# A change to a kernel

A Trainium2 kernel in Tile. Each change is traced through the code before it is run; then its result is given, and at the end why.

## The inputs

From the reference program:

~~~python
D_MODEL = 1024
BATCH = 1
SEQ = 1024
DEPTH = 1
GRID_W = 64
CTX_LEN = 256
A_HEADS = 4
A_DK = 128
A_DV = 128
A_KW = A_HEADS * A_DK
A_VW = A_HEADS * A_DV
A_CHUNK = 16
B_WIDTH = 1024
B_HEADDIM = 64
B_HEADS = B_WIDTH // B_HEADDIM
B_GROUPS = 4
B_HPG = B_HEADS // B_GROUPS
B_STATE = 128
B_CONV = 5
B_CONV_CH = B_WIDTH + 2 * B_GROUPS * B_STATE
B_CHUNK = 128
IN_SIZES = (A_KW, A_KW, A_KW, A_VW, A_VW, B_WIDTH, B_CONV_CH, B_HEADS, B_HEADS, D_MODEL, D_MODEL)
IN_COLS = sum(IN_SIZES)
IN_SPLITS = tuple(int(s) for s in np.cumsum(IN_SIZES)[:-1])
DN_ALPHA = (2 * DEPTH) ** 0.25
DN_BETA = (8 * DEPTH) ** -0.25
LN_EPS = 1e-5
RMS_EPS = 1e-6
F_FLOOR = 1e-30
kernel_name = "hybrid_hgrn2_ssd_prefix_dit"
_first_inputs = setup_inputs
_narrow_inputs = setup_inputs
~~~

The reference program's inputs, by name, type and shape:

~~~text
x: float32 [1, 1024, 1024]
c: float32 [1, 1024]
ctx: float32 [1, 256, 1024]
c_ctx: float32 [1024]
w_mod: float32 [1, 1024, 3072]
b_mod: float32 [1, 3072]
w_in: float32 [1, 1024, 7712]
a_lb_logits: float32 [2, 1, 512]
a_norm_w: float32 [1, 128]
b_conv_w: float32 [1, 5, 2048]
b_conv_b: float32 [1, 2048]
b_dt_bias: float32 [1, 2, 16]
b_a_log: float32 [1, 2, 16]
b_d: float32 [1, 16]
b_norm_w: float32 [1, 1024]
w_proj_a: float32 [1, 512, 1024]
w_proj_b: float32 [1, 1024, 1024]
w_out: float32 [1, 1024, 1024]
ln_g: float32 [1, 1024]
ln_b: float32 [1, 1024]
~~~

## The kernel

This version passes the check below. Parts that the changes do not touch are left out, as marked.

~~~python
import numpy as np
import concourse.bass as bass
from concourse import mybir
P = 128
D = 1024
KT = D // P
L = 1024
LC = 256
NT = L // P
NTC = LC // P
NTA = NT + NTC
ROW = 64
DN_ALPHA = 2.0 ** 0.25
LN_EPS = 1e-5
RMS_EPS = 1e-6
F_FLOOR = 1e-30
AH = 4
BH = 16
BG = 4
HPG = 4
O_Q, O_FF, O_FB, O_I, O_G, O_Z, O_X, O_DT, O_GA, O_GB = (
    0, 512, 1024, 1536, 2048, 2560, 3584, 5632, 5664, 6688)
LEVELS = (1, 2, 4, 8, 16, 32, 64)
AHEAD = 600
AHEAD = 600
AHEAD = 600
F32 = mybir.dt.float32
F32R = mybir.dt.float32r
U8 = mybir.dt.uint8
AF = mybir.ActivationFunctionType
ALU = mybir.AluOpType
PSUM = bass.MemoryType.PSUM
DRAM = bass.MemoryType.DRAM
C_ID, C_LE, C_GE, C_ONE, C_SEL, C_TOT = 0, 128, 256, 384, 512, 576
def constants():
    r = np.arange(P)
    cols = [np.eye(P), r[:, None] <= r[None, :], r[:, None] >= r[None, :], np.ones((P, P)),
            np.tile(np.eye(NT).reshape(1, -1), (P, 1))]
    x = r[:, None] ^ r[None, :]
    masks = [(x >= h) & (x < 2 * h) for h in LEVELS]
    return (np.concatenate([np.asarray(a, np.float32) for a in cols], axis=1),
            np.concatenate(masks, axis=1).astype(np.float32))
def sub(t, base, dims):
    return bass.AP(t.tensor, t.offset + base, [list(t.ap[0])] + [list(d) for d in dims])
def hybrid(tc, x, c, ctx, c_ctx, w_mod, b_mod, w_in, lb_logits, a_norm_w, conv_w, conv_b, dt_bias,
           a_log, b_d, b_norm_w, w_pa, w_pb, w_o, ln_g, ln_b, consts, masks, out):
    from contextlib import ExitStack
    nc = tc.nc
    V, S, T, G = nc.vector, nc.scalar, nc.tensor, nc.gpsimd
    x2, ctx2 = x[0], ctx[0]
    w_in3 = w_in[0].rearrange("(k p) c -> p k c", p=P)
# ... lines 52 to 55 left out
    def pool(st, name, bufs=1, **kw):
        return st.enter_context(tc.tile_pool(name=name, bufs=bufs, **kw))
    with root:
        cp = pool(root, "const")
        wp = pool(root, "wstream", 2)
# ... lines 61 to 63 left out
        def pj(name):
            return ps.tile([P, 512], F32, tag="pj", bufs=3, name=name)
        def sc(name):
            return ps.tile([P, 512], F32, tag="sc", bufs=5, name=name)
        def h4(name, dtype=F32, shape=(P, L)):
            return hp.tile(list(shape), dtype, tag="h4", bufs=20, name=name)
        def ahead(n=AHEAD):
            return tc.high_priority(offset=n)
        cst = cp.tile([P, C_TOT], F32, name="cst")
        nc.sync.dma_start(cst, consts)
        ident = cst[:, C_ID:C_ID + P]
        m_le = cst[:, C_LE:C_LE + P]
        m_ge = cst[:, C_GE:C_GE + P]
        ones = cst[:, C_ONE:C_ONE + P]
        sel = lambda i: cst[:, C_SEL + i * NT:C_SEL + (i + 1) * NT]
        epsr = cp.tile([P, 1], F32, name="epsr")
        V.memset(epsr, RMS_EPS)
        epsl = cp.tile([P, 1], F32, name="epsl")
        V.memset(epsl, LN_EPS)
        ya_d = dp.tile([AH * P, L], F32, name="ya_d")
        yb_d = dp.tile([D, L], F32, name="yb_d")
        ga_d = dp.tile([D, L], F32, name="ga_d")
        gb_d = dp.tile([D, L], F32, name="gb_d")
        cum_d = dp.tile([2, BH, L], F32, name="cum_d")
        ecum_d = dp.tile([2, BH, L], F32, name="ecum_d")
        def split(raw, hi, lo):
            S.copy(hi, raw)
            V.tensor_tensor(lo, raw, hi, ALU.subtract)
        def load_w(src, kn, n, name):
            with ahead():
                raw = wp.tile([P, kn, n], F32, tag="wr", name=name + "r")
                hi = wp.tile([P, kn, n], F32R, tag="wh", name=name + "h")
                lo = wp.tile([P, kn, n], F32R, tag="wl", name=name + "l")
                nc.sync.dma_start(raw, src)
                split(raw, hi, lo)
            return hi, lo
        def mm3(dst, pairs, first=True, last=True):
            n = len(pairs)
            for i, ((ah, al), (bh, bl)) in enumerate(pairs):
                T.matmul(dst, ah, bh, start=(first and i == 0), stop=False)
                T.matmul(dst, al, bh, start=False, stop=False)
                T.matmul(dst, ah, bl, start=False, stop=(last and i == n - 1))
# ... lines 106 to 108 left out
        parts_l = [(0, 512), (512, 512)]
        parts_a = parts_l + [(L, LC)]
        def hsl(k, t0, n):
            if t0 < L:
                return hh[k][:, t0:t0 + n], hl[k][:, t0:t0 + n]
            return hc[k // 4][:, k % 4, :], hc[2 + k // 4][:, k % 4, :]
        def w_col(col, name):
            return load_w(w_in3[:, :, col:col + P], KT, P, name)
        def proj(col, parts, name, w=None):
            hi, lo = w or w_col(col, name)
            for t0, n in parts:
                acc = pj(f"{name}_{t0}")
                mm3(acc[:, :n], [((hi[:, k, :], lo[:, k, :]), hsl(k, t0, n)) for k in range(KT)])
                yield t0, n, acc[:, :n]
        with ExitStack() as st:
            sp = pool(st, "stage")
            nrow = 73
            rows = sp.tile([P, P], F32, name="rows")
# ... lines 127 to 134 left out
            rows2 = sp.tile([P, P], F32, name="rows2")
            S.dma_start(rows2[:80, :], conv_w[0].rearrange("t (b p) -> (t b) p", p=P))
            bd8 = sp.tile([8, 2], F32, name="bd8")
            S.dma_start(bd8, b_d[0].rearrange("(j i) -> j i", i=2))
            bdr = sp.tile([8, 2, 64], F32, name="bdr")
            V.tensor_copy(bdr, bd8[:].unsqueeze(2).broadcast_to([8, 2, 64]))
            wms, xs = {}, {}
            def load_mod(k):
                wms[k] = sp.tile([P, KT, 2, P], F32, tag="wm", bufs=3, name=f"wm{k}")
                for s_ in range(2):
                    nc.sync.dma_start(wms[k][:, :, s_, :], w_mod3[:, :, s_, k * P:(k + 1) * P])
            def load_x(src, i, n):
                for j in range(n):
                    xt = sp.tile([P, D], F32, name=f"xt{i + j}")
                    r = (i + j) % NT
                    nc.sync.dma_start(xt, src[r * P:(r + 1) * P, :])
                    xs[i + j] = xt
            load_mod(0)
            load_x(x2, 0, 4)
            w_ff = w_col(O_FF, "f00")
            load_mod(1)
            w_fb = w_col(O_FB, "f10")
            load_x(x2, 4, 4)
            load_mod(2)
            load_x(ctx2, 8, 2)
            par = cp.tile([P, 176], F32, name="par")
            tp = sc("tp")
            T.transpose(tp[:, :nrow], rows[:nrow, :], ident[:nrow, :nrow])
# ... lines 163 to 172 left out
            cact = cp.tile([P, 16], F32, name="cact")
# ... lines 174 to 177 left out
            modc = cp.tile([P, 2, KT, 2], F32, name="modc")
            for k in range(KT):
# ... lines 180 to 185 left out
                mrow = sp.tile([2, 256], F32, tag="mrow", bufs=2, name=f"mrow{k}")
# ... lines 187 to 192 left out
                for t0, n in parts_a:
# ... lines 194 to 197 left out
                    hm = sp.tile([P, 512], F32, tag="hm", bufs=3, name=f"hm{t0}_{k}")
# ... lines 199 to 206 left out
            sm = sp.tile([P, 8], F32, name="sm")
            mx = sp.tile([P, 8], F32, name="mx")
            lbc = cp.tile([P, 8], F32, name="lbc")
            oml = cp.tile([P, 8], F32, name="oml")
# ... lines 211 to 221 left out
        NQ = 2 * NTA * BH
        DT = tp_.tile([P, 2, NTA, BH], F32, name="DT")
        NCU = tp_.tile([P, 2, NTA, BH], F32, name="NCU")
        WU = tp_.tile([P, 2, NTA, BH], F32, name="WU")
        DEC = tp_.tile([P, 2, NTA, BH], F32, name="DEC")
        gst = ExitStack()
        gp = pool(gst, "gla")
        mk8 = gp.tile([P, len(LEVELS) * P], U8, name="mk8")
        mk = gp.tile([P, L], F32, tag="KX", bufs=2, name="mk")[:, :len(LEVELS) * P]
        nc.sync.dma_start(mk, masks)
        V.tensor_copy(mk8, mk)
        NA = NTA * P
        def gt(tag, bufs, shape, name):
            return gp.tile([P] + list(shape), F32, tag=tag, bufs=bufs, name=name)
        def a_proj(h, pre=None):
            u = {}
            Tt = gt("T", 2, [2, NA], f"T{h}")
            for d, o in ((0, O_FF), (1, O_FB)):
                if pre is None:
                    gen = proj(o + h * P, parts_a, f"f{d}{h}")
                else:
                    gen = [(t0, n, pre[1][d, t0][:, :n]) for t0, n in parts_l]
                    gen += list(proj(0, parts_a[2:], f"f{d}{h}", w=pre[0][d]))
                for t0, n, acc in gen:
                    with ahead():
                        S.activation(Tt[:, d, t0:t0 + n], acc, AF.Sigmoid)
                V.tensor_scalar(Tt[:, d, :], Tt[:, d, :], oml[:, d * 4 + h:d * 4 + h + 1],
                                lbc[:, d * 4 + h:d * 4 + h + 1], ALU.mult, ALU.add)
            u["T"] = Tt
            vt = gt("vt", 2, [NTA, P], f"vt{h}")
            for t0, n, acc in proj(O_I + h * P, parts_a, f"i{h}"):
                with ahead():
                    iT = gt("kt", 3, [512], f"iT{h}_{t0}")
                    S.copy(iT[:, :n], acc)
                tv = sc(f"tv{h}_{t0}")
                for i in range(n // P):
                    T.transpose(tv[:, i * P:(i + 1) * P], iT[:, i * P:(i + 1) * P], ident)
                S.copy(vt[:, t0 // P:(t0 + n) // P, :], tv[:, :n].rearrange("p (a b) -> p a b", b=P))
            u["v"] = vt
            q = gt("q", 2, [L], f"q{h}")
            for t0, n, acc in proj(O_Q + h * P, parts_l, f"q{h}"):
                with ahead():
                    S.copy(q[:, t0:t0 + n], acc)
            u["q"] = q
            return u
        def a_gate(h):
            gs = gt("ky", 2, [L], f"gs{h}")
            for t0, n, acc in proj(O_G + h * P, parts_l, f"g{h}"):
                with ahead():
                    S.activation(gs[:, t0:t0 + n], acc, AF.Silu)
            return gs
        def a_scan(h, u):
            Tt, vt, q = u["T"], u["v"], u["q"]
            K = gt("K", 1, [2, NA], f"K{h}")
            S.activation(K, Tt, AF.Identity, scale=-1.0, bias=1.0)
            V.tensor_scalar(Tt, Tt, F_FLOOR, None, ALU.max)
            Q = gt("Q", 1, [2, L], f"Q{h}")
            for d in range(2):
                V.tensor_tensor(Q[:, d, :], q, Tt[:, 1 - d, :L], ALU.mult)
            kk = gt("ky", 2, [L], f"kk{h}")
            V.tensor_tensor(kk, K[:, 0, :L], K[:, 1, :L], ALU.add)
            PT = gt("PT", 1, [L], f"PT{h}")
            for b in range(2):
                pd = sc(f"pd{h}_{b}")
                for i in range(4):
                    t = (b * 4 + i) * P
                    T.matmul(pd[:, i * P:(i + 1) * P], kk[:, t:t + P], q[:, t:t + P], start=True, stop=True)
                S.copy(PT[:, b * 512:(b + 1) * 512], pd)
            Ka, Qa, Ta = K[:], Q[:], Tt[:]
            for li, lv in enumerate(LEVELS):
                w = 2 * lv
                KX = gt("KX", 2, [L], f"KX{h}_{lv}")
# ... lines 294 to 307 left out
                V.tensor_tensor(qv, qv, sub(Ta, NA + lv, [[w, L // w], [-NA - lv, 2], [0, lv]]), ALU.mult)
                ta = sub(Ta, 0, [[NA, 2], [w, NA // w]])
                V.tensor_tensor(ta, ta, sub(Ta, lv, [[NA, 2], [w, NA // w]]), ALU.mult)
            Sa = gt("S", 1, [2, NT, P], f"S{h}")
            S0 = gt("S0", 1, [2, P], f"S0{h}")
            for d, order in ((0, (8, 9, 0, 1, 2, 3, 4, 5, 6)), (1, (9, 8, 7, 6, 5, 4, 3, 2, 1))):
                prev = None
                for b0 in range(0, 9, 4):
# ... lines 316 to 318 left out
                        T.transpose(tk[:, j * P:(j + 1) * P], K[:, d, i * P:(i + 1) * P], ident)
                    kt = gt("kt", 3, [512], f"kt{h}_{d}_{b0}")
                    S.copy(kt[:, :len(tiles) * P], tk[:, :len(tiles) * P])
                    ub = sc(f"ub{h}_{d}_{b0}")
                    for j, i in enumerate(tiles):
                        T.matmul(ub[:, j * P:(j + 1) * P], kt[:, j * P:(j + 1) * P], vt[:, i, :], start=True, stop=True)
                    for j, i in enumerate(tiles):
# ... lines 326 to 332 left out
                            nxt = Sa[:, d, dst, :]
                            V.scalar_tensor_tensor(nxt, prev, Tt[:, d, i * P:i * P + 1], uj, ALU.mult, ALU.add)
                        prev = nxt
            return PT, Sa, Q
        def rms_rows(ss, n, alloc, name):
            rs = cp.tile([NT, P], F32, tag="rs", bufs=1, name=f"rs_{name}")
            S.activation(rs, ss[:NT, :P], AF.Sqrt, scale=1.0 / n, bias=epsr[:NT, :])
            V.reciprocal(rs, rs)
            rd = dp.tile([NT, P], F32, name=f"rd_{name}")
            nc.sync.dma_start(rd, rs)
            rb = alloc(f"rb_{name}")
            nc.sync.dma_start(rb, bass.AP(rd.tensor, rd[:].offset, [[0, P], [1, L]]))
            return rb
        def a_out(h, u, PT, Sa, Q, gs):
            vt = u["v"]
            ss = sc(f"ss{h}")
            for b in range(2):
                po = sc(f"po{h}_{b}")
                for i in range(4):
                    t = b * 4 + i
                    o = po[:, i * P:(i + 1) * P]
                    T.matmul(o, vt[:, t, :], PT[:, t * P:(t + 1) * P], start=True, stop=False)
                    T.matmul(o, Sa[:, 0, t, :], Q[:, 1, t * P:(t + 1) * P], start=False, stop=False)
                    T.matmul(o, Sa[:, 1, t, :], Q[:, 0, t * P:(t + 1) * P], start=False, stop=True)
                osq = gt("kt", 3, [512], f"osq{h}_{b}")
                S.activation(osq, po, AF.Square)
                V.tensor_tensor(gs[:, b * 512:(b + 1) * 512], po, gs[:, b * 512:(b + 1) * 512], ALU.mult)
                for i in range(4):
                    t = b * 4 + i
                    T.matmul(ss[:NT, :P], sel(t), osq[:, i * P:(i + 1) * P], start=(t == 0), stop=(t == NT - 1))
            rb = rms_rows(ss, P, lambda n: gt("ky", 2, [L], n), f"a{h}")
            V.scalar_tensor_tensor(gs, gs, na_col, rb, ALU.mult, ALU.mult)
            nc.sync.dma_start(ya_d[h * P:(h + 1) * P, :], gs)
        def gate_proj(o, dst, b, alloc, name):
            for t0, n, acc in proj(o + b * P, parts_l, f"{name}{b}"):
                with ahead():
                    g = alloc(f"{name}{b}_{t0}")
                    S.activation(g, acc, AF.Sigmoid)
                    nc.sync.dma_start(dst[b * P:(b + 1) * P, t0:t0 + n], g)
        def time_steps():
            wd_r = wp.tile([P, KT, 32], F32, tag="wr", name="wd_r")
            nc.sync.dma_start(wd_r, w_in3[:, :, O_DT:O_DT + 32])
            wd = wp.tile([P, KT, 2, 32], F32R, tag="wh", name="wd")
            S.copy(wd[:, :, 0, :], wd_r)
            V.tensor_tensor(wd[:, :, 1, :], wd_r, wd[:, :, 0, :], ALU.subtract)
            dtp = gt("K", 1, [2, NA], "dtp")[:64, 0, :]
            for t0, n in parts_a:
                acc = pj(f"dt{t0}")
# ... lines 381 to 383 left out
                    T.matmul(acc[:64, :n], a, hi, start=(k == 0), stop=False)
                    T.matmul(acc[:64, :n], a, lo, start=False, stop=(k == KT - 1))
                S.copy(dtp[:, t0:t0 + n], acc[:64, :n])
            w1, w2 = gt("ky", 2, [L], "dtw1"), gt("ky", 2, [L], "dtw2")
            w3, w4 = gt("KX", 2, [L], "dtw3"), gt("KX", 2, [L], "dtw4")
            q4 = lambda a: a.rearrange("p (a b c) -> p a b c", a=2, b=NTA)
            dtf, e, sr = (w1[:, i * NQ:(i + 1) * NQ] for i in range(3))
# ... lines 391 to 398 left out
            for i in range(NTA):
                dst = ta[:, i * 64:(i + 1) * 64] if i < NT else tb[:, (i - NT) * 64:(i - NT + 1) * 64]
                T.transpose(dst, dtp[:, i * P:(i + 1) * P], ident[:64, :64])
            dtx = q4(dtf)
            for bank, i0, n in ((ta, 0, NT), (tb, NT, NTC)):
                half = lambda o: sub(bank[:], o, [[16, 2], [64, n], [1, BH]])
                S.copy(dtx[:, :, i0:i0 + n, :], half(0))
# ... lines 406 to 418 left out
            fl = lambda t: t[:].rearrange("p a b c -> p (a b c)")
            V.scalar_tensor_tensor(fl(DT), dtf, 0.0, ac, ALU.max, ALU.add)
            V.tensor_tensor(q4(daf), DT, bcast(an), ALU.mult)
            cu, to = sc("cu"), sc("to")
            N1 = NTA * BH
            T.matmul(cu[:, :N1], m_le, daf[:, :N1], start=True, stop=True)
            T.matmul(cu[:, N1:2 * N1], m_ge, daf[:, N1:], start=True, stop=True)
# ... lines 426 to 429 left out
            V.tensor_tensor(fl(WU), to[:, :NQ], CUf, ALU.subtract)
            S.activation(fl(WU), fl(WU), AF.Exp)
            V.tensor_tensor(fl(WU), fl(WU), fl(DT), ALU.mult)
            crow, erow = gt("Q", 1, [2, L], "crow")[:BH], gt("S", 1, [2, L], "erow")[:BH]
            for d in range(2):
                for b in range(2):
                    tr = sc(f"cr{d}{b}")
# ... lines 437 to 439 left out
                    S.activation(erow[:, d, b * 512:(b + 1) * 512], tr[:BH, :], AF.Exp)
            nc.sync.dma_start(cum_d[:].rearrange("d h t -> h d t"), crow)
            nc.sync.dma_start(ecum_d[:].rearrange("d h t -> h d t"), erow)
        u = a_proj(0, ((w_ff, w_fb), accs))
        time_steps()
        for h in range(AH):
            r = a_scan(h, u)
            gs = a_gate(h)
            a_out(h, u, *r, gs)
            if h + 1 < AH:
                u = a_proj(h + 1)
        for b in range(KT):
            gate_proj(O_GA, ga_d, b, lambda n: gt("kt", 3, [512], n), "ga")
        gst.close()
        sst = ExitStack()
        bp = pool(sst, "ssd")
        def bt_(tag, bufs, shape, name):
            return bp.tile([P] + list(shape), F32, tag=tag, bufs=bufs, name=name)
        def conv(acc, n, dst, blk, row, name):
            with ahead():
                raw = bt_("raw", 3, [512], f"rw{name}")
                S.copy(raw[:, :n], acc)
                S.activation(dst, acc, AF.Identity, scale=cw_col(2, blk), bias=cb_col(blk))
            d3 = dst.rearrange("p (a b) -> p a b", b=row)
            r3 = raw[:, :n].rearrange("p (a b) -> p a b", b=row)
            for t, o in ((0, -2), (1, -1), (3, 1), (4, 2)):
                a, z = max(0, -o), row - max(0, o)
                V.scalar_tensor_tensor(d3[:, :, a:z], r3[:, :, a + o:z + o], cw_col(t, blk), d3[:, :, a:z],
                                       ALU.mult, ALU.add)
            S.activation(dst, dst, AF.Silu)
        def b_proj(g):
            xc = bt_("xc", 2, [2, L], f"xc{g}")
            xcc = bt_("xcc", 1, [2, LC], f"xcc{g}")
            for j in range(2):
                blk = 2 * g + j
                for t0, n, acc in proj(O_X + blk * P, parts_a, f"x{blk}"):
                    dst = xc[:, j, t0:t0 + n] if t0 < L else xcc[:, j, :]
                    conv(acc, n, dst, blk, ROW if t0 < L else LC, f"x{blk}_{t0}")
            Bc = bt_("bc", 3, [L], f"B{g}")
            Bcc = bt_("bcc", 1, [LC], f"Bc{g}")
            for t0, n, acc in proj(O_X + D + g * P, parts_a, f"B{g}"):
                dst = Bc[:, t0:t0 + n] if t0 < L else Bcc[:]
                conv(acc, n, dst, 8 + g, ROW if t0 < L else LC, f"B{g}_{t0}")
            Cc = bt_("bc", 3, [L], f"C{g}")
            for t0, n, acc in proj(O_X + D + 512 + g * P, parts_l, f"C{g}"):
                conv(acc, n, Cc[:, t0:t0 + n], 12 + g, ROW, f"C{g}_{t0}")
            return dict(xc=xc, xcc=xcc, B=Bc, Bc=Bcc, C=Cc)
        def b_scan(g, u):
            xc, Bc, Cc = u["xc"], u["B"], u["C"]
            xt = bt_("xt", 1, [NT, 2 * P], f"xt{g}")
# ... lines 490 to 494 left out
                        src = xc[:, j, (i0 + i) * P:(i0 + i + 1) * P] if i0 < NT else u["xcc"][:, j, i * P:(i + 1) * P]
                        T.transpose(tx[:, i * 256 + j * P:i * 256 + (j + 1) * P], src, ident)
                S.copy(xt[:, i0:i0 + 2, :] if i0 < NT else xtc, tx[:].rearrange("p (a b) -> p a b", a=2))
            bt = bt_("ez", 4, [NT, P], f"bt{g}")
            btc = bt_("AM", 4, [NTC, P], f"btc{g}")
            for i0, n in ((8, 2), (0, 4), (4, 4)):
                tx = sc(f"bb{g}_{i0}")
                for i in range(n):
                    src = Bc[:, (i0 + i) * P:(i0 + i + 1) * P] if i0 < NT else u["Bc"][:, i * P:(i + 1) * P]
                    T.transpose(tx[:, i * P:(i + 1) * P], src, ident)
                S.copy(bt[:, i0:i0 + n, :] if i0 < NT else btc, tx[:, :n * P].rearrange("p (a b) -> p a b", a=n))
            x_tok = lambda i: xt[:, i, :] if i < NT else xtc[:, i - NT, :]
            b_tok = lambda i: bt[:, i, :] if i < NT else btc[:, i - NT, :]
            y = xc
            for j in range(2):
# ... lines 510 to 517 left out
                for dst, m in ((CBu, m_le), (CBl, m_ge)):
                    V.tensor_tensor(dst[:, b * 512:(b + 1) * 512].rearrange("p (a b) -> p a b", b=P), c3,
                                    m.unsqueeze(1).broadcast_to([P, 4, P]), ALU.mult)
            orders = ((8, 9, 0, 1, 2, 3, 4, 5, 6, 7), (9, 8, 7, 6, 5, 4, 3, 2, 1, 0))
            prev = [None, None]
            ed = [None, None]
            for pos in range(NTA):
                for d in range(2):
                    i = orders[d][pos]
                    if i < NT:
                        b = i // 4
                        if pos == 2 or pos == 6:
                            ed[d] = bt_("ez", 4, [2, 512], f"e{g}_{d}_{b}")
                            for j in range(2):
                                h0 = HPG * g + 2 * j
                                src = ecum_d[d, h0, b * 512:b * 512 + 512]
# ... lines 534 to 550 left out
                                    ALU.mult)
                    ub = sc(f"bu{g}_{d}_{i}")
                    T.matmul(ub[:, :256], b_tok(i), xw[:].rearrange("p a b -> p (a b)"), start=True, stop=True)
                    ns = bt_("st", 4, [256], f"st{g}_{d}_{i}")
                    if pos == 0:
                        S.copy(ns, ub[:, :256])
                    else:
                        for hq in range(HPG):
                            V.scalar_tensor_tensor(ns[:, hq * 64:(hq + 1) * 64], prev[d][:, hq * 64:(hq + 1) * 64],
                                                   DEC[:, d, i, HPG * g + hq:HPG * g + hq + 1],
                                                   ub[:, hq * 64:(hq + 1) * 64], ALU.mult, ALU.add)
                    prev[d] = ns
            for j in range(2):
                for b in range(2):
                    yi = sc(f"yi{g}_{j}_{b}")
                    for hd_ in range(2):
# ... lines 567 to 571 left out
                        A, M = bt_("AM", 4, [512], f"A{hd}_{b}"), bt_("AM", 4, [512], f"M{hd}_{b}")
# ... lines 573 to 580 left out
                                                   ALU.mult, ALU.add)
                        S.activation(A, A, AF.Exp)
                        V.tensor_tensor(M, M, A, ALU.mult)
                        for i in range(4):
                            t = b * 4 + i
                            T.matmul(yi[hd_ * 64:(hd_ + 1) * 64, i * P:(i + 1) * P], xt[:, t, hq * 64:(hq + 1) * 64],
                                     M[:, i * P:(i + 1) * P], start=True, stop=True)
                    ysl = y[:, j, b * 512:(b + 1) * 512]
                    V.tensor_tensor(ysl, ysl, yi, ALU.add)
            return y
        yb = {}
        def b_out(g, y):
            ss = sc(f"bss{g}")
            for j in range(2):
                blk = 2 * g + j
                zs = bt_("ez", 4, [L], f"z{blk}")
                for t0, n, acc in proj(O_Z + blk * P, parts_l, f"z{blk}"):
                    with ahead():
                        S.activation(zs[:, t0:t0 + n], acc, AF.Silu)
                V.tensor_tensor(y[:, j, :], y[:, j, :], zs, ALU.mult)
                for b in range(2):
                    sq = bt_("AM", 4, [512], f"sq{blk}_{b}")
                    S.activation(sq, y[:, j, b * 512:(b + 1) * 512], AF.Square)
                    for i in range(4):
                        t = b * 4 + i
                        T.matmul(ss[:NT, :P], sel(t), sq[:, i * P:(i + 1) * P], start=(j == 0 and t == 0),
                                 stop=(j == 1 and t == NT - 1))
            rb = rms_rows(ss, 2 * P, lambda n: bt_("ez", 4, [L], n), f"b{g}")
            for j in range(2):
                blk = 2 * g + j
                V.scalar_tensor_tensor(y[:, j, :], y[:, j, :], nb_col(blk), rb, ALU.mult, ALU.mult)
                if g + 1 < BG:
                    nc.sync.dma_start(yb_d[blk * P:(blk + 1) * P, :], y[:, j, :])
                else:
                    yb[blk] = (h4(f"ybh{blk}", F32R), h4(f"ybl{blk}", F32R))
                    split(y[:, j, :], *yb[blk])
        gb_alloc = lambda n: bt_("raw", 3, [512], n)
        gates = list(range(KT))
        u = b_proj(0)
        for g in range(BG):
            y = b_scan(g, u)
            b_out(g, y)
            if g + 1 < BG:
                u = b_proj(g + 1)
                gate_proj(O_GB, gb_d, gates.pop(0), gb_alloc, "gb")
        for b in gates:
            gate_proj(O_GB, gb_d, b, gb_alloc, "gb")
        pa3 = w_pa[0].rearrange("(k p) c -> p k c", p=P)
        pb3 = w_pb[0].rearrange("(k p) c -> p k c", p=P)
        def load_y(src, k, hi, lo, raw, name):
            nc.sync.dma_start(raw, src[k * P:(k + 1) * P, :])
            split(raw, hi, lo)
            return hi, lo
# ... lines 634 to 647 left out
        with ExitStack() as st:
            fp = pool(st, "fin")
            def f4(name, dtype=F32, shape=(P, L)):
                return fp.tile(list(shape), dtype, tag="f4", bufs=24, name=name)
# ... lines 652 to 683 left out
            for nh in range(2):
                cs = slice(nh * 512, (nh + 1) * 512)
                wo = []
                for k in range(KT):
                    with ahead():
                        wr = wp.tile([P, 512], F32, tag="wr", name=f"wor{nh}_{k}")
# ... lines 690 to 693 left out
                for t in range(NT):
# ... lines 695 to 698 left out
                    if nh == 0:
                        rr.append(f4(f"r{t}"))
                        nc.sync.dma_start(rr[t], x2[ts, :])
                        st_.append(cp.tile([P, 2, 6], F32, name=f"bs{t}"))
                    r, bs = rr[t], st_[t]
                    go = wp.tile([P, 512], F32, tag="wh", name=f"go{nh}_{t}")
# ... lines 705 to 709 left out
                    mv = cp.tile([P, 4], F32, tag="mv", bufs=2, name=f"mv{t}")
# ... lines 711 to 716 left out
_INS = ['x', 'c', 'ctx', 'c_ctx', 'w_mod', 'b_mod', 'w_in', 'a_lb_logits', 'a_norm_w', 'b_conv_w', 'b_conv_b',
        'b_dt_bias', 'b_a_log', 'b_d', 'b_norm_w', 'w_proj_a', 'w_proj_b', 'w_out', 'ln_g', 'ln_b']
def kernel(**inputs):
# ... lines 720 to 724 left out
    for name, a in [(n, inputs[n]) for n in _INS] + list(zip(("consts", "masks"), constants())):
        a = np.ascontiguousarray(a)
        arrays[f"in_{name}_dram"] = a
        args.append(nc.dram_tensor(f"in_{name}_dram", a.shape, mybir.dt.from_np(a.dtype), kind="ExternalInput").ap())
    o = nc.dram_tensor("out_0_dram", (1, L, D), F32, kind="ExternalOutput").ap()
# ... lines 730 to 734 left out
~~~

## The check

Each version is built for the chip and then run in the instruction-level simulator with its race detector on. The run must end, and the outputs must be finite and agree with the reference within bounds. A version can fail by a data race, a semaphore race, a deadlock, NaN or inf, wrong values, a read of memory that it has not written, or a refusal by the build. The simulator fills memory that was never written with NaN and refuses most reads of bytes that still belong to an earlier tile. Tile gives a tile its slot at its first write; tiles of one tag take their slots in the order in which the code first writes them, while other ready work may be reordered; a deadlock over slots is found when the kernel is built. The race detector takes semaphore waits and drains, with what follows from them, as order. Queue order serves between TensorE's matmuls and transposes, except in the row-tile case below; on another engine it does not order a compute instruction's write after an earlier compute instruction's read, whatever the distance. It also counts as data races, when nothing orders them, two engines on one PSUM bank and 32-partition quadrant, reads included; two matmuls from different row tiles of one tiling mode into one bank and quadrant; and two Pool instructions in which different Q7 cores both read or both write the same 16 partitions, the cores being counted from each operand's start partition. A wait on an engine's compute instruction covers its earlier compute instructions. Most reads of SBUF or PSUM bytes last written under another tensor's name are refused, padding included.

## Change 1, to the kernel above

~~~diff
--- before.py
+++ after.py
@@ -1,3 +1,5 @@
+from collections import deque
+from itertools import chain
 import numpy as np
 import concourse.bass as bass
 from concourse import mybir
@@ -22,8 +24,9 @@
     0, 512, 1024, 1536, 2048, 2560, 3584, 5632, 5664, 6688)
 LEVELS = (1, 2, 4, 8, 16, 32, 64)
 AHEAD = 600
-AHEAD = 600
-AHEAD = 600
+GRAIN = 512
+FILL_T, FILL_A, FILL_B = 1.0, 1.0, 1.0
+GATES = (1, 1, 1, 5)
 F32 = mybir.dt.float32
 F32R = mybir.dt.float32r
 U8 = mybir.dt.uint8
@@ -42,6 +45,30 @@
             np.concatenate(masks, axis=1).astype(np.float32))
 def sub(t, base, dims):
     return bass.AP(t.tensor, t.offset + base, [list(t.ap[0])] + [list(d) for d in dims])
+class Fill:
+    def __init__(self):
+        self.q = deque()
+    def add(self, gen, name):
+        self.q.append((name, gen))
+    def step(self):
+        while self.q:
+            try:
+                return next(self.q[0][1])
+            except StopIteration:
+                self.q.popleft()
+        return None
+    def until(self, name):
+        while any(n == name for n, _ in self.q):
+            self.step()
+    def window(self, scan, rate):
+        due = 0.0
+        for w in scan:
+            due += w * rate
+            while due > 0:
+                done = self.step()
+                if done is None:
+                    break
+                due -= done
 def hybrid(tc, x, c, ctx, c_ctx, w_mod, b_mod, w_in, lb_logits, a_norm_w, conv_w, conv_b, dt_bias,
            a_log, b_d, b_norm_w, w_pa, w_pb, w_o, ln_g, ln_b, consts, masks, out):
     from contextlib import ExitStack
@@ -70,7 +97,8 @@
         def ahead(n=AHEAD):
             return tc.high_priority(offset=n)
         cst = cp.tile([P, C_TOT], F32, name="cst")
-        nc.sync.dma_start(cst, consts)
+        with tc.high_priority():
+            nc.sync.dma_start(cst, consts)
         ident = cst[:, C_ID:C_ID + P]
         m_le = cst[:, C_LE:C_LE + P]
         m_ge = cst[:, C_GE:C_GE + P]
@@ -149,14 +177,15 @@
                     r = (i + j) % NT
                     nc.sync.dma_start(xt, src[r * P:(r + 1) * P, :])
                     xs[i + j] = xt
-            load_mod(0)
-            load_x(x2, 0, 4)
-            w_ff = w_col(O_FF, "f00")
-            load_mod(1)
-            w_fb = w_col(O_FB, "f10")
-            load_x(x2, 4, 4)
-            load_mod(2)
-            load_x(ctx2, 8, 2)
+            with tc.high_priority():
+                load_mod(0)
+                load_x(x2, 0, 4)
+                w_ff = w_col(O_FF, "f00")
+                load_mod(1)
+                w_fb = w_col(O_FB, "f10")
+                load_x(x2, 4, 4)
+                load_mod(2)
+                load_x(ctx2, 8, 2)
             par = cp.tile([P, 176], F32, name="par")
             tp = sc("tp")
             T.transpose(tp[:, :nrow], rows[:nrow, :], ident[:nrow, :nrow])
@@ -233,18 +262,18 @@
         NA = NTA * P
         def gt(tag, bufs, shape, name):
             return gp.tile([P] + list(shape), F32, tag=tag, bufs=bufs, name=name)
-        def a_proj(h, pre=None):
-            u = {}
+        def a_proj(h, u, pre=None):
             Tt = gt("T", 2, [2, NA], f"T{h}")
             for d, o in ((0, O_FF), (1, O_FB)):
                 if pre is None:
                     gen = proj(o + h * P, parts_a, f"f{d}{h}")
                 else:
                     gen = [(t0, n, pre[1][d, t0][:, :n]) for t0, n in parts_l]
-                    gen += list(proj(0, parts_a[2:], f"f{d}{h}", w=pre[0][d]))
+                    gen = chain(gen, proj(0, parts_a[2:], f"f{d}{h}", w=pre[0][d]))
                 for t0, n, acc in gen:
                     with ahead():
                         S.activation(Tt[:, d, t0:t0 + n], acc, AF.Sigmoid)
+                    yield n / GRAIN
                 V.tensor_scalar(Tt[:, d, :], Tt[:, d, :], oml[:, d * 4 + h:d * 4 + h + 1],
                                 lbc[:, d * 4 + h:d * 4 + h + 1], ALU.mult, ALU.add)
             u["T"] = Tt
@@ -257,19 +286,21 @@
                 for i in range(n // P):
                     T.transpose(tv[:, i * P:(i + 1) * P], iT[:, i * P:(i + 1) * P], ident)
                 S.copy(vt[:, t0 // P:(t0 + n) // P, :], tv[:, :n].rearrange("p (a b) -> p a b", b=P))
+                yield n / GRAIN
             u["v"] = vt
             q = gt("q", 2, [L], f"q{h}")
             for t0, n, acc in proj(O_Q + h * P, parts_l, f"q{h}"):
                 with ahead():
                     S.copy(q[:, t0:t0 + n], acc)
+                yield n / GRAIN
             u["q"] = q
-            return u
-        def a_gate(h):
-            gs = gt("ky", 2, [L], f"gs{h}")
+        def a_gate(h, u):
             for t0, n, acc in proj(O_G + h * P, parts_l, f"g{h}"):
                 with ahead():
-                    S.activation(gs[:, t0:t0 + n], acc, AF.Silu)
-            return gs
+                    if t0 == 0:
+                        u["gs"] = gt("ky", 2, [L], f"gs{h}")
+                    S.activation(u["gs"][:, t0:t0 + n], acc, AF.Silu)
+                yield n / GRAIN
         def a_scan(h, u):
             Tt, vt, q = u["T"], u["v"], u["q"]
             K = gt("K", 1, [2, NA], f"K{h}")
@@ -280,6 +311,7 @@
                 V.tensor_tensor(Q[:, d, :], q, Tt[:, 1 - d, :L], ALU.mult)
             kk = gt("ky", 2, [L], f"kk{h}")
             V.tensor_tensor(kk, K[:, 0, :L], K[:, 1, :L], ALU.add)
+            yield 1.0
             PT = gt("PT", 1, [L], f"PT{h}")
             for b in range(2):
                 pd = sc(f"pd{h}_{b}")
@@ -287,6 +319,7 @@
                     t = (b * 4 + i) * P
                     T.matmul(pd[:, i * P:(i + 1) * P], kk[:, t:t + P], q[:, t:t + P], start=True, stop=True)
                 S.copy(PT[:, b * 512:(b + 1) * 512], pd)
+            yield 1.0
             Ka, Qa, Ta = K[:], Q[:], Tt[:]
             for li, lv in enumerate(LEVELS):
                 w = 2 * lv
@@ -308,6 +341,7 @@
                 V.tensor_tensor(qv, qv, sub(Ta, NA + lv, [[w, L // w], [-NA - lv, 2], [0, lv]]), ALU.mult)
                 ta = sub(Ta, 0, [[NA, 2], [w, NA // w]])
                 V.tensor_tensor(ta, ta, sub(Ta, lv, [[NA, 2], [w, NA // w]]), ALU.mult)
+                yield 1.0
             Sa = gt("S", 1, [2, NT, P], f"S{h}")
             S0 = gt("S0", 1, [2, P], f"S0{h}")
             for d, order in ((0, (8, 9, 0, 1, 2, 3, 4, 5, 6)), (1, (9, 8, 7, 6, 5, 4, 3, 2, 1))):
@@ -319,6 +353,7 @@
                         T.transpose(tk[:, j * P:(j + 1) * P], K[:, d, i * P:(i + 1) * P], ident)
                     kt = gt("kt", 3, [512], f"kt{h}_{d}_{b0}")
                     S.copy(kt[:, :len(tiles) * P], tk[:, :len(tiles) * P])
+                    yield 0.3
                     ub = sc(f"ub{h}_{d}_{b0}")
                     for j, i in enumerate(tiles):
                         T.matmul(ub[:, j * P:(j + 1) * P], kt[:, j * P:(j + 1) * P], vt[:, i, :], start=True, stop=True)
@@ -333,7 +368,8 @@
                             nxt = Sa[:, d, dst, :]
                             V.scalar_tensor_tensor(nxt, prev, Tt[:, d, i * P:i * P + 1], uj, ALU.mult, ALU.add)
                         prev = nxt
-            return PT, Sa, Q
+                    yield 0.2
+            yield from a_out(h, u, PT, Sa, Q)
         def rms_rows(ss, n, alloc, name):
             rs = cp.tile([NT, P], F32, tag="rs", bufs=1, name=f"rs_{name}")
             S.activation(rs, ss[:NT, :P], AF.Sqrt, scale=1.0 / n, bias=epsr[:NT, :])
@@ -343,8 +379,9 @@
             rb = alloc(f"rb_{name}")
             nc.sync.dma_start(rb, bass.AP(rd.tensor, rd[:].offset, [[0, P], [1, L]]))
             return rb
-        def a_out(h, u, PT, Sa, Q, gs):
+        def a_out(h, u, PT, Sa, Q):
             vt = u["v"]
+            gs = u["gs"]
             ss = sc(f"ss{h}")
             for b in range(2):
                 po = sc(f"po{h}_{b}")
@@ -357,6 +394,7 @@
                 osq = gt("kt", 3, [512], f"osq{h}_{b}")
                 S.activation(osq, po, AF.Square)
                 V.tensor_tensor(gs[:, b * 512:(b + 1) * 512], po, gs[:, b * 512:(b + 1) * 512], ALU.mult)
+                yield 0.5
                 for i in range(4):
                     t = b * 4 + i
                     T.matmul(ss[:NT, :P], sel(t), osq[:, i * P:(i + 1) * P], start=(t == 0), stop=(t == NT - 1))
@@ -369,12 +407,14 @@
                     g = alloc(f"{name}{b}_{t0}")
                     S.activation(g, acc, AF.Sigmoid)
                     nc.sync.dma_start(dst[b * P:(b + 1) * P, t0:t0 + n], g)
+                yield n / GRAIN
         def time_steps():
-            wd_r = wp.tile([P, KT, 32], F32, tag="wr", name="wd_r")
-            nc.sync.dma_start(wd_r, w_in3[:, :, O_DT:O_DT + 32])
-            wd = wp.tile([P, KT, 2, 32], F32R, tag="wh", name="wd")
-            S.copy(wd[:, :, 0, :], wd_r)
-            V.tensor_tensor(wd[:, :, 1, :], wd_r, wd[:, :, 0, :], ALU.subtract)
+            with ahead():
+                wd_r = wp.tile([P, KT, 32], F32, tag="wr", name="wd_r")
+                nc.sync.dma_start(wd_r, w_in3[:, :, O_DT:O_DT + 32])
+                wd = wp.tile([P, KT, 2, 32], F32R, tag="wh", name="wd")
+                S.copy(wd[:, :, 0, :], wd_r)
+                V.tensor_tensor(wd[:, :, 1, :], wd_r, wd[:, :, 0, :], ALU.subtract)
             dtp = gt("K", 1, [2, NA], "dtp")[:64, 0, :]
             for t0, n in parts_a:
                 acc = pj(f"dt{t0}")
@@ -384,6 +424,7 @@
                     T.matmul(acc[:64, :n], a, hi, start=(k == 0), stop=False)
                     T.matmul(acc[:64, :n], a, lo, start=False, stop=(k == KT - 1))
                 S.copy(dtp[:, t0:t0 + n], acc[:64, :n])
+                yield 0.0
             w1, w2 = gt("ky", 2, [L], "dtw1"), gt("ky", 2, [L], "dtw2")
             w3, w4 = gt("KX", 2, [L], "dtw3"), gt("KX", 2, [L], "dtw4")
             q4 = lambda a: a.rearrange("p (a b c) -> p a b c", a=2, b=NTA)
@@ -399,6 +440,7 @@
             for i in range(NTA):
                 dst = ta[:, i * 64:(i + 1) * 64] if i < NT else tb[:, (i - NT) * 64:(i - NT + 1) * 64]
                 T.transpose(dst, dtp[:, i * P:(i + 1) * P], ident[:64, :64])
+            yield 1.0
             dtx = q4(dtf)
             for bank, i0, n in ((ta, 0, NT), (tb, NT, NTC)):
                 half = lambda o: sub(bank[:], o, [[16, 2], [64, n], [1, BH]])
@@ -419,6 +461,7 @@
             fl = lambda t: t[:].rearrange("p a b c -> p (a b c)")
             V.scalar_tensor_tensor(fl(DT), dtf, 0.0, ac, ALU.max, ALU.add)
             V.tensor_tensor(q4(daf), DT, bcast(an), ALU.mult)
+            yield 3.0
             cu, to = sc("cu"), sc("to")
             N1 = NTA * BH
             T.matmul(cu[:, :N1], m_le, daf[:, :N1], start=True, stop=True)
@@ -430,6 +473,7 @@
             V.tensor_tensor(fl(WU), to[:, :NQ], CUf, ALU.subtract)
             S.activation(fl(WU), fl(WU), AF.Exp)
             V.tensor_tensor(fl(WU), fl(WU), fl(DT), ALU.mult)
+            yield 1.0
             crow, erow = gt("Q", 1, [2, L], "crow")[:BH], gt("S", 1, [2, L], "erow")[:BH]
             for d in range(2):
                 for b in range(2):
@@ -440,16 +484,23 @@
                     S.activation(erow[:, d, b * 512:(b + 1) * 512], tr[:BH, :], AF.Exp)
             nc.sync.dma_start(cum_d[:].rearrange("d h t -> h d t"), crow)
             nc.sync.dma_start(ecum_d[:].rearrange("d h t -> h d t"), erow)
-        u = a_proj(0, ((w_ff, w_fb), accs))
-        time_steps()
+        fill = Fill()
+        ua = [{} for _ in range(AH)]
+        fill.add(a_proj(0, ua[0], ((w_ff, w_fb), accs)), "a0")
+        for _ in range(2 * len(parts_a)):
+            fill.step()
+        fill.window(time_steps(), FILL_T)
+        fill.until("a0")
         for h in range(AH):
-            r = a_scan(h, u)
-            gs = a_gate(h)
-            a_out(h, u, *r, gs)
+            fill.add(a_gate(h, ua[h]), f"g{h}")
             if h + 1 < AH:
-                u = a_proj(h + 1)
-        for b in range(KT):
-            gate_proj(O_GA, ga_d, b, lambda n: gt("kt", 3, [512], n), "ga")
+                fill.add(a_proj(h + 1, ua[h + 1]), f"a{h + 1}")
+            else:
+                for b in range(KT):
+                    fill.add(gate_proj(O_GA, ga_d, b, lambda n: gt("kt", 3, [512], n), "ga"), "ga")
+            fill.window(a_scan(h, ua[h]), FILL_A)
+            fill.until(f"a{h + 1}")
+        fill.until("ga")
         gst.close()
         sst = ExitStack()
         bp = pool(sst, "ssd")
@@ -457,7 +508,7 @@
             return bp.tile([P] + list(shape), F32, tag=tag, bufs=bufs, name=name)
         def conv(acc, n, dst, blk, row, name):
             with ahead():
-                raw = bt_("raw", 3, [512], f"rw{name}")
+                raw = bt_("raw", 2, [512], f"rw{name}")
                 S.copy(raw[:, :n], acc)
                 S.activation(dst, acc, AF.Identity, scale=cw_col(2, blk), bias=cb_col(blk))
             d3 = dst.rearrange("p (a b) -> p a b", b=row)
@@ -467,7 +518,7 @@
                 V.scalar_tensor_tensor(d3[:, :, a:z], r3[:, :, a + o:z + o], cw_col(t, blk), d3[:, :, a:z],
                                        ALU.mult, ALU.add)
             S.activation(dst, dst, AF.Silu)
-        def b_proj(g):
+        def b_proj(g, u):
             xc = bt_("xc", 2, [2, L], f"xc{g}")
             xcc = bt_("xcc", 1, [2, LC], f"xcc{g}")
             for j in range(2):
@@ -475,15 +526,18 @@
                 for t0, n, acc in proj(O_X + blk * P, parts_a, f"x{blk}"):
                     dst = xc[:, j, t0:t0 + n] if t0 < L else xcc[:, j, :]
                     conv(acc, n, dst, blk, ROW if t0 < L else LC, f"x{blk}_{t0}")
+                    yield n / GRAIN
             Bc = bt_("bc", 3, [L], f"B{g}")
             Bcc = bt_("bcc", 1, [LC], f"Bc{g}")
             for t0, n, acc in proj(O_X + D + g * P, parts_a, f"B{g}"):
                 dst = Bc[:, t0:t0 + n] if t0 < L else Bcc[:]
                 conv(acc, n, dst, 8 + g, ROW if t0 < L else LC, f"B{g}_{t0}")
+                yield n / GRAIN
             Cc = bt_("bc", 3, [L], f"C{g}")
             for t0, n, acc in proj(O_X + D + 512 + g * P, parts_l, f"C{g}"):
                 conv(acc, n, Cc[:, t0:t0 + n], 12 + g, ROW, f"C{g}_{t0}")
-            return dict(xc=xc, xcc=xcc, B=Bc, Bc=Bcc, C=Cc)
+                yield n / GRAIN
+            u.update(xc=xc, xcc=xcc, B=Bc, Bc=Bcc, C=Cc)
         def b_scan(g, u):
             xc, Bc, Cc = u["xc"], u["B"], u["C"]
             xt = bt_("xt", 1, [NT, 2 * P], f"xt{g}")
@@ -495,7 +549,7 @@
                         src = xc[:, j, (i0 + i) * P:(i0 + i + 1) * P] if i0 < NT else u["xcc"][:, j, i * P:(i + 1) * P]
                         T.transpose(tx[:, i * 256 + j * P:i * 256 + (j + 1) * P], src, ident)
                 S.copy(xt[:, i0:i0 + 2, :] if i0 < NT else xtc, tx[:].rearrange("p (a b) -> p a b", a=2))
-            bt = bt_("ez", 4, [NT, P], f"bt{g}")
+            bt = bt_("ez", 3, [NT, P], f"bt{g}")
             btc = bt_("AM", 4, [NTC, P], f"btc{g}")
             for i0, n in ((8, 2), (0, 4), (4, 4)):
                 tx = sc(f"bb{g}_{i0}")
@@ -503,6 +557,7 @@
                     src = Bc[:, (i0 + i) * P:(i0 + i + 1) * P] if i0 < NT else u["Bc"][:, i * P:(i + 1) * P]
                     T.transpose(tx[:, i * P:(i + 1) * P], src, ident)
                 S.copy(bt[:, i0:i0 + n, :] if i0 < NT else btc, tx[:, :n * P].rearrange("p (a b) -> p a b", a=n))
+            yield 0.5
             x_tok = lambda i: xt[:, i, :] if i < NT else xtc[:, i - NT, :]
             b_tok = lambda i: bt[:, i, :] if i < NT else btc[:, i - NT, :]
             y = xc
@@ -518,6 +573,7 @@
                 for dst, m in ((CBu, m_le), (CBl, m_ge)):
                     V.tensor_tensor(dst[:, b * 512:(b + 1) * 512].rearrange("p (a b) -> p a b", b=P), c3,
                                     m.unsqueeze(1).broadcast_to([P, 4, P]), ALU.mult)
+            yield 0.5
             orders = ((8, 9, 0, 1, 2, 3, 4, 5, 6, 7), (9, 8, 7, 6, 5, 4, 3, 2, 1, 0))
             prev = [None, None]
             ed = [None, None]
@@ -527,7 +583,7 @@
                     if i < NT:
                         b = i // 4
                         if pos == 2 or pos == 6:
-                            ed[d] = bt_("ez", 4, [2, 512], f"e{g}_{d}_{b}")
+                            ed[d] = bt_("ez", 3, [2, 512], f"e{g}_{d}_{b}")
                             for j in range(2):
                                 h0 = HPG * g + 2 * j
                                 src = ecum_d[d, h0, b * 512:b * 512 + 512]
@@ -551,7 +607,7 @@
                                     ALU.mult)
                     ub = sc(f"bu{g}_{d}_{i}")
                     T.matmul(ub[:, :256], b_tok(i), xw[:].rearrange("p a b -> p (a b)"), start=True, stop=True)
-                    ns = bt_("st", 4, [256], f"st{g}_{d}_{i}")
+                    ns = bt_("st", 3, [256], f"st{g}_{d}_{i}")
                     if pos == 0:
                         S.copy(ns, ub[:, :256])
                     else:
@@ -560,6 +616,7 @@
                                                    DEC[:, d, i, HPG * g + hq:HPG * g + hq + 1],
                                                    ub[:, hq * 64:(hq + 1) * 64], ALU.mult, ALU.add)
                     prev[d] = ns
+                    yield 0.3
             for j in range(2):
                 for b in range(2):
                     yi = sc(f"yi{g}_{j}_{b}")
@@ -581,31 +638,41 @@
                                                    ALU.mult, ALU.add)
                         S.activation(A, A, AF.Exp)
                         V.tensor_tensor(M, M, A, ALU.mult)
+                        yield 0.6
                         for i in range(4):
                             t = b * 4 + i
                             T.matmul(yi[hd_ * 64:(hd_ + 1) * 64, i * P:(i + 1) * P], xt[:, t, hq * 64:(hq + 1) * 64],
                                      M[:, i * P:(i + 1) * P], start=True, stop=True)
                     ysl = y[:, j, b * 512:(b + 1) * 512]
                     V.tensor_tensor(ysl, ysl, yi, ALU.add)
-            return y
+            yield from b_out(g, y, u)
         yb = {}
-        def b_out(g, y):
+        def z_proj(g, u):
+            for j in range(2):
+                blk = 2 * g + j
+                zs = None
+                for t0, n, acc in proj(O_Z + blk * P, parts_l, f"z{blk}"):
+                    with ahead():
+                        if zs is None:
+                            zs = u[f"z{j}"] = bt_("z", 2, [L], f"z{blk}")
+                        S.activation(zs[:, t0:t0 + n], acc, AF.Silu)
+                    yield n / GRAIN
+        def b_out(g, y, u):
+            fill.until(f"z{g}")
             ss = sc(f"bss{g}")
             for j in range(2):
                 blk = 2 * g + j
-                zs = bt_("ez", 4, [L], f"z{blk}")
-                for t0, n, acc in proj(O_Z + blk * P, parts_l, f"z{blk}"):
-                    with ahead():
-                        S.activation(zs[:, t0:t0 + n], acc, AF.Silu)
+                zs = u[f"z{j}"]
                 V.tensor_tensor(y[:, j, :], y[:, j, :], zs, ALU.mult)
                 for b in range(2):
                     sq = bt_("AM", 4, [512], f"sq{blk}_{b}")
                     S.activation(sq, y[:, j, b * 512:(b + 1) * 512], AF.Square)
+                    yield 0.2
                     for i in range(4):
                         t = b * 4 + i
                         T.matmul(ss[:NT, :P], sel(t), sq[:, i * P:(i + 1) * P], start=(j == 0 and t == 0),
                                  stop=(j == 1 and t == NT - 1))
-            rb = rms_rows(ss, 2 * P, lambda n: bt_("ez", 4, [L], n), f"b{g}")
+            rb = rms_rows(ss, 2 * P, lambda n: bt_("ez", 3, [L], n), f"b{g}")
             for j in range(2):
                 blk = 2 * g + j
                 V.scalar_tensor_tensor(y[:, j, :], y[:, j, :], nb_col(blk), rb, ALU.mult, ALU.mult)
@@ -614,17 +681,21 @@
                 else:
                     yb[blk] = (h4(f"ybh{blk}", F32R), h4(f"ybl{blk}", F32R))
                     split(y[:, j, :], *yb[blk])
-        gb_alloc = lambda n: bt_("raw", 3, [512], n)
-        gates = list(range(KT))
-        u = b_proj(0)
+        gb_alloc = lambda n: bt_("raw", 2, [512], n)
+        ub_ = [{} for _ in range(BG)]
+        fill.add(b_proj(0, ub_[0]), "b0")
+        fill.until("b0")
+        gate = 0
         for g in range(BG):
-            y = b_scan(g, u)
-            b_out(g, y)
+            fill.add(z_proj(g, ub_[g]), f"z{g}")
             if g + 1 < BG:
-                u = b_proj(g + 1)
-                gate_proj(O_GB, gb_d, gates.pop(0), gb_alloc, "gb")
-        for b in gates:
-            gate_proj(O_GB, gb_d, b, gb_alloc, "gb")
+                fill.add(b_proj(g + 1, ub_[g + 1]), f"b{g + 1}")
+            for _ in range(GATES[g]):
+                fill.add(gate_proj(O_GB, gb_d, gate, gb_alloc, "gb"), "gb")
+                gate += 1
+            fill.window(b_scan(g, ub_[g]), FILL_B)
+            fill.until(f"b{g + 1}")
+        fill.until("gb")
         pa3 = w_pa[0].rearrange("(k p) c -> p k c", p=P)
         pb3 = w_pb[0].rearrange("(k p) c -> p k c", p=P)
         def load_y(src, k, hi, lo, raw, name):
~~~

### Trace

**Step 1. Inventory, in diff order.**
- Imports and constants: `deque`, `chain`; `GRAIN`, the `FILL_*` rates, `GATES = (1, 1, 1, 5)`.
- `Fill`: a queue of generators, which decides only the emission order.
- `cst` and the first loads go under `tc.high_priority()`: tags `wm`, `wr`, `wh`, `wl`.
- `a_proj`, `a_gate`, `a_scan`, `a_out` become generators: `T`, `vt`, `q`, `ky`, `kt`, `K`, `Q`, `PT`, `KX`, `S`, and PSUM `pj` 3, `sc` 5.
- `gate_proj` yields; `time_steps` yields, and its weight load is ahead (`wr`, `wh`).
- Driver of part A: the gate and next head run inside the scan.
- Part B: `raw` 3 to 2, `ez` 4 to 3, `st` 4 to 3, new tag `z` 2; `b_proj`, `b_scan`, `z_proj`, `b_out` are generators.
- Driver of part B: z, next group and gates run inside the scan.

Parts of a_scan, b_scan, kernel and time_steps are left out and are not judged.

**Step 2. The queue.** Can a consumer run before its producer is exhausted? `until(name)` loops while an entry has that name, and `step` pops only on `StopIteration`. The tail code (`u["q"] = q`, `u.update(...)`) therefore runs before `until` returns. A pop also advances the next entry by one step, which is harmless. `b_out` calls `fill.until(f"z{g}")` from inside `window`, but the running generator is the scan, which is never in the deque, so nothing is re-entered. Every `yield` stands outside a `with ahead()` block, so no priority leaks into another generator. `GATES` sums to 8, giving gates 0 to 7.

**Step 3. Criterion for slots.** First writes within one tag keep code order. If, in emission order, each tag has no more live tiles than bufs at every first write, the earliest pending instruction can always proceed. The live counts are walked below.

**Step 4. Head 0 with preloads.** `gen = chain(gen, proj(...))` delays the context matmuls until both sigmoids of that direction are emitted, so `pj` needs fewer live tiles than before. Six steps cover 3 parts × 2 directions. The generator then rests before the second `V.tensor_scalar`, which is emitted on step 7. Outside `a_proj`, `T0` is first read in `a_scan(0)`, after `fill.until("a0")`.

**Step 5. `time_steps`.** `wd` takes a `wh` slot. The readers of `w_ff` and `w_fb` were emitted in the six steps, so one is free. Could an i0 weight load interleave with `wd` still in use? The loop yields 0.0, `due` stays 0 and `while due > 0` takes no step; all `dt` matmuls come first. At `yield 1.0`, `ta` and `tb` are live in `sc`, and a fill step adds one `tv`: three of five. The a0 tail uses `kt`, `vt`, `q`, never `ky`, `KX`, `K`, `Q` or `S`. The dtw tiles are not squeezed.

**Step 6. `ky`, 2 slots.** `kk0` is written before the first `yield 1.0`. `due` = 1, so the gate steps and `gs0` takes the second slot: live kk, gs. The `pd` matmuls end `kk0`. The second yield emits the gate's second half, since the gate heads the queue. `gs = u["gs"]` in `a_out` follows after seven more level yields, so the key exists and both halves are written. `rb_a0` takes kk's slot. `kk1` comes after `gs0` was sent to `ya_d`. Heads 1 to 3 repeat this: the queue is empty at each start because `until(f"a{h + 1}")` drained it. The old allocation of gs before its projection is now at the first write, within the same count.

**Step 7. Other part A tags.** `T`, `vt` and `q` hold heads h and h+1; h-1 has ended. In `kt`, one scan tile can live across `yield 0.3`, and an `iT` is read by its transposes before its own yield: at most two of three. `osq` across `yield 0.5` is the same. With `due` bounded by the rate, a 0.3 yield triggers at most one step anyway. For h = 3 the ga tiles are written and sent within a step. In `sc`, `ss` plus `tv` is two.

**Step 8. PSUM accumulation.** Could foreign matmuls break a group? `ss` is accumulated over two halves with a yield between. The Trainium skill's PSUM page says a start flag clears bits over its bank and the quadrants written. The inserted groups go to other tiles, and each tile is a whole 2 KiB bank, so `ss` keeps its bits. `mm3` and the `po` groups have no yield inside.

**Step 9. `ez`, 3 slots.** `bt` is first. At pos 2, e_0_0 and e_1_1 fill the rest: three. At pos 6, d = 0 wants e_0_1; e_0_0 served i = 0..3 at pos 2..5 and has ended. Then e_1_0 follows e_1_1, which served i = 7..4. By the end of pos 9 `bt` has ended. z has left this tag, so `rb` finds a slot. The count closes at exactly three.

**Step 10. `st`, 3 slots.** Pos 0 makes s00 and s01. Pos 1, d = 0 makes s10 from s00: three live, then s00 ends. d = 1 makes s11 from s01 in s00's place. Pos 5 repeats the pattern. Three suffice, as far as the printed readers show.

**Step 11. Prefetched group tags.** `xc` 2 holds g (as `y`) and g+1. `xcc` and `bcc`, 1 slot each: group g's printed readers are the transposes before `yield 0.5`, so g+1's first write follows them. `bc` 3: B0, C0, B1, then C1 needs B0, whose printed readers are the early transposes; the left-out CB lines appear to lie before the second `yield 0.5`. B2 is emitted in scan 1, after all of C0's uses. `raw` 2: a conv tile is consumed, or a gate tile sent, within its step. `z` 2: z0 and z1 are read in `b_out(0)`; z2 and z3 are emitted in scan 1.

**Step 12. `h4`, 20 slots.** The last group writes four yb tiles while gb gates may still read `hh` and `hl`. `b_proj(3)` was drained before scan 3, so the four `hc` tiles have ended and supply four slots. Gates left after the scan do not block them.

**Step 13. Space.** Part B grows by 8192 − 4096 − 2048 − 1024 = 1024 bytes per partition. The total cannot be formed, but the printed part A tags sum to about 94 KB against about 76 KB printed in part B, before left-out tiles. The growth is small.

**Step 14. Operands.** No new operand form appears: `z` is an fp32 SBUF tile written by ScalarE and read by VectorE. Priorities move ready work only, and dependencies order the accesses.

**Step 15. Weighing.** The riskiest new access is the one-slot `xcc`/`bcc` and the third `bc` slot being rewritten inside the scan. The readers emitted before the first two `yield 0.5` lines close it. Next is `ez` at exactly three, closed by z's own tag. The forecast is a pass; residual doubt lies in the left-out lines and in space.

Verdict before the run: it passes the check (chance of passing: 86 in 100).

### Result

The version passed the check.

## Why change 1 passed

A near version deadlocked:

~~~text
DeadlockException: Deadlock detected!
Tile q0r_950 (needed by I-953, InstDMACopy from kernel.py::125) is waiting for a slot of tag 'wr' of pool 'wstream' (bufs=2); all of that tag's slots are held by i0r_846, wd_r_641.
Tile wd_643 (needed by I-644, InstTensorCopy from kernel.py::415) is waiting for a slot of tag 'wh' of pool 'wstream' (bufs=2); all of that tag's slots are held by f00h_131, f10h_140.
If the tiles on a line above must be live at the same time, raise bufs= for their tag or give some of them another tag.
  line 798, in kernel: with tile.TileContext(nc) as tc:
~~~

From that version to this one (the hunks that bear on the fault; 7 others are left out):

~~~diff
--- before.py
+++ after.py
@@ -410,9 +410,10 @@
                 yield n / GRAIN
         def time_steps():
-            wd_r = wp.tile([P, KT, 32], F32, tag="wr", name="wd_r")
-            nc.sync.dma_start(wd_r, w_in3[:, :, O_DT:O_DT + 32])
-            wd = wp.tile([P, KT, 2, 32], F32R, tag="wh", name="wd")
-            S.copy(wd[:, :, 0, :], wd_r)
-            V.tensor_tensor(wd[:, :, 1, :], wd_r, wd[:, :, 0, :], ALU.subtract)
+            with ahead():
+                wd_r = wp.tile([P, KT, 32], F32, tag="wr", name="wd_r")
+                nc.sync.dma_start(wd_r, w_in3[:, :, O_DT:O_DT + 32])
+                wd = wp.tile([P, KT, 2, 32], F32R, tag="wh", name="wd")
+                S.copy(wd[:, :, 0, :], wd_r)
+                V.tensor_tensor(wd[:, :, 1, :], wd_r, wd[:, :, 0, :], ALU.subtract)
             dtp = gt("K", 1, [2, NA], "dtp")[:64, 0, :]
             for t0, n in parts_a:
@@ -487,4 +488,6 @@
         ua = [{} for _ in range(AH)]
         fill.add(a_proj(0, ua[0], ((w_ff, w_fb), accs)), "a0")
+        for _ in range(2 * len(parts_a)):
+            fill.step()
         fill.window(time_steps(), FILL_T)
         fill.until("a0")
~~~

The place most easily broken is the two-slot tag `wh` at `wd`. `w_ff` and `w_fb` (f00h, f10h) fill it before `time_steps`, and their context matmuls are emitted inside `a_proj(0, ...)`. `for _ in range(2 * len(parts_a))` runs six steps, 3 parts × 2 directions, so both context projections come before `wd` is first written.

The near version lacks that loop. `window` starts `time_steps`, whose dt loop yields 0.0 and so steps nothing. `wd` and all three dt `pj` tiles therefore come first in code. The message shows wd_643 waiting for a `wh` slot held by f00h_131 and f10h_140. Likely the rest of the cycle is tag `pj`: the dt tiles precede the context tiles in first-write order, and the dt matmuls need `wd`. The `wr` line follows: wd_r stays held because its copy into `wd` cannot run.

Deciding rule: tiles of one tag are first written in code order, as the check text states; the message names the held slots. `with ahead()` alone would not release f00h or f10h (not run). The smaller `ez`, `st` and `raw` counts fit the printed lifetimes. With z still in `ez`, `bt`, two e tiles and two z tiles could want five of four slots.

On a chip. No chip run of this version is shown, and a pass in the simulator leaves that open.

The trace in hindsight. The forecast was right. Step 5 decided it, with step 4's six-step count: the readers of `w_ff` and `w_fb` precede `wd`. The recount agrees: `ez` peaks at three, `st` at three, part B grows by 1024 bytes, the printed tags give 94080 and 75776 bytes. Step 15 ranked `xcc`, `bcc` and `bc` as riskiest, whereas the near run broke at `wh`. Steps 4 (where `accs` lives), 9 and 10 (readers of `ed` and `prev`), 11 (the CB lines) and 12 (`hc` in tag h4) leaned on left-out lines. The pass settles the slot counts and the space for this build.

To carry over. When straight-line emission becomes interleaved generators, check for each tag whose slots are all taken that the last readers of a tile held from earlier code are emitted before the next first write of that tag, or at least that those readers do not queue behind it in another tag such as `pj`.
